# A change to a kernel

A Trainium2 kernel in Tile. Each change is traced through the code before it is run; then its result is given, and at the end why.

## The inputs

From the reference program:

~~~python
D_MODEL = 2048
BATCH = 1
SEQ = 256
DEPTH = 1
N_META = 16
POOL_WIDTH = D_MODEL
POOL_WINDOWS = (2, 4, 8, 16)
N_POOL_GROUPS = len(POOL_WINDOWS)
POOL_GROUP = POOL_WIDTH // N_POOL_GROUPS
CONV_WIDTH = D_MODEL
CONV_K = 3
N_BRANCHES = 2
FFN_HIDDEN = ((8 * D_MODEL // 3 + 255) // 256) * 256
IN_PROJ_WIDTH = POOL_WIDTH + 3 * CONV_WIDTH + N_BRANCHES * D_MODEL
EPS = 1e-6
kernel_name = "hybrid_pool_shortconv_gated_block"
_drawn_inputs = setup_inputs
def setup_inputs(seed: int = 0) -> dict:
    key = jax.random.key(seed)
    ks = jax.random.split(key, 16)
    f32 = jnp.float32
    nrm = lambda k, shape, scale: jax.random.normal(k, shape, f32) * scale
    return {
        "x": nrm(ks[0], (BATCH, SEQ, D_MODEL), 1.0),
        "meta_tokens": nrm(ks[1], (N_META, D_MODEL), 1.0),
        "norm_mix_g": 1.0 + nrm(ks[2], (D_MODEL,), 0.02),
        "w_in": nrm(ks[3], (D_MODEL, IN_PROJ_WIDTH), D_MODEL ** -0.5),
        "b_gate": nrm(ks[4], (N_BRANCHES * D_MODEL,), 0.02),
        "pool_w": nrm(ks[5], (N_POOL_GROUPS, POOL_GROUP, POOL_GROUP), POOL_GROUP ** -0.5),
        "pool_scale": 1.0 + nrm(ks[6], (POOL_WIDTH,), 0.02),
        "conv_w": nrm(ks[7], (CONV_K, CONV_WIDTH), CONV_K ** -0.5),
        "conv_out_w": nrm(ks[8], (CONV_WIDTH, D_MODEL), CONV_WIDTH ** -0.5),
        "w_o": nrm(ks[9], (D_MODEL, D_MODEL), D_MODEL ** -0.5),
        "norm_ffn_g": 1.0 + nrm(ks[10], (D_MODEL,), 0.02),
        "w_gate_up": nrm(ks[11], (D_MODEL, 2 * FFN_HIDDEN), D_MODEL ** -0.5),
        "w_down": nrm(ks[12], (FFN_HIDDEN, D_MODEL), FFN_HIDDEN ** -0.5),
        "norm_final_g": 1.0 + nrm(ks[13], (D_MODEL,), 0.02),
    }
def setup_inputs(seed=0):
    import zlib
    import numpy as np
    out = dict(_drawn_inputs(seed))
    spreads = {}
    factors = {'norm_mix_g': 2.862,
     'b_gate': 8.0,
     'pool_scale': 26.689,
     'norm_ffn_g': 14.405,
     'norm_final_g': 7.683}
    for name, (base, spread) in spreads.items():
        noise = np.random.default_rng([zlib.crc32(name.encode()), seed]).standard_normal(out[name].shape)
        drawn = base * np.exp(spread * noise) if base else spread * noise
        out[name] = __import__('jax').numpy.asarray(drawn.astype(out[name].dtype))
    for name, factor in factors.items():
        out[name] = (out[name] * factor).astype(out[name].dtype)
    return out
~~~

## The kernel

This version passes the check below.

~~~python
from contextlib import ExitStack
import concourse.bass as bass
import concourse.tile as tile
from concourse import mybir
from concourse._compat import with_exitstack
from concourse.masks import make_identity
F32 = mybir.dt.float32
F32R = mybir.dt.float32r
AF = mybir.ActivationFunctionType
ALU = mybir.AluOpType
PSUM = bass.MemoryType.PSUM
P = 128
D = 2048
KT = D // P
NMETA = 16
SEQ = 256
T = NMETA + SEQ
HALO = 2
NH = SEQ + HALO
WINDOWS = (2, 4, 8, 16)
GT = KT // len(WINDOWS)
FF = 5632
FT = FF // P
EPS = 1e-6
CH = 8
HEAD = CH // 2
LOADS_AHEAD = 4
SPLITS_AHEAD = 2
BW = 4
BC = BW * P
NC = D // BC
NB = SEQ // P
FC = FF // BC
C_GMIX, C_CONV, C_GFFN = 0, 16, 64
NCONST = 80
CPAD = 96
SPAD = 34
TPAD = 320
T0 = TPAD - T
@with_exitstack
def block_kernel(ctx: ExitStack, tc: tile.TileContext, xT, xn, gfin, consts, spread, weights, out):
    nc = tc.nc
    one = ctx.enter_context(tc.tile_pool(name="one", bufs=1))
    apool = ctx.enter_context(tc.tile_pool(name="apool", bufs=1))
    wraw = ctx.enter_context(tc.tile_pool(name="wraw", bufs=5))
    whi = ctx.enter_context(tc.tile_pool(name="whi", bufs=3))
    wlo = ctx.enter_context(tc.tile_pool(name="wlo", bufs=3))
    ps = ctx.enter_context(tc.tile_pool(name="ps", bufs=8, space=PSUM))
    scope = ExitStack()
    spool = scope.enter_context(tc.tile_pool(name="spool", bufs=KT))
    early = ExitStack()
    tmp = early.enter_context(tc.tile_pool(name="tmp", bufs=1))
    cst = one.tile([P, CPAD], F32, name="cst")
    xall = one.tile([P, KT, T], F32, name="xall", tag="stream")
    ones = one.tile([P, P], F32, name="ones")
    ident = one.tile([P, P], F32, name="ident")
    nc.scalar.dma_start(out=cst[:, :NCONST], in_=consts)
    nc.vector.memset(ones, 1.0)
    def col(base, j):
        return cst[:, base + j : base + j + 1]
    def bank():
        return ps.tile([P, 512], F32, name="acc")
    def ring(name, n=SEQ):
        return tmp.tile([P, n], F32, name=name, tag="ring", bufs=10)
    def keep(name, slot):
        return tmp.tile([P, NH], F32, name=name, tag=f"keep{slot}")
    dummy = bank()
    for _ in range(WARM):
        nc.tensor.matmul(out=dummy[:, :P], lhsT=ones, rhs=ones, start=True, stop=True)
    make_identity(nc, ident)
    raws, splits = {}, {}
    n_chunks = weights.shape[0]
    def load(c, eng=None, parts=1):
        raw = wraw.tile([P, CH * P], F32, name="raw")
        step = CH * P // parts
        for s in range(0, CH * P, step):
            (eng or nc.sync).dma_start(out=raw[:, s : s + step], in_=weights[c, :, s : s + step])
        raws[c] = raw
    def split_weights(c, parts=1):
        raw = raws.pop(c)
        hi = whi.tile([P, CH * P], F32R, name="hi")
        lo = wlo.tile([P, CH * P], F32R, name="lo")
        step = CH * P // parts
        for s in range(0, CH * P, step):
            q = slice(s, s + step)
            nc.scalar.copy(out=hi[:, q], in_=raw[:, q])
            nc.vector.tensor_tensor(out=lo[:, q], in0=raw[:, q], in1=hi[:, q], op=ALU.subtract)
        splits[c] = hi, lo
    state = {"tile": 0, "loaded": 0, "split": 0}
    def advance(c):
        while state["loaded"] < min(c + LOADS_AHEAD + 1, n_chunks):
            load(state["loaded"])
            state["loaded"] += 1
        while state["split"] < min(c + SPLITS_AHEAD + 1, n_chunks):
            split_weights(state["split"])
            state["split"] += 1
    def next_tile():
        c, i = divmod(state["tile"], CH)
        if i == 0:
            advance(c)
            splits.pop(c - 1, None)
        state["tile"] += 1
        hi, lo = splits[c]
        return hi[:, i * P : (i + 1) * P], lo[:, i * P : (i + 1) * P]
    def next_block():
        c, i = divmod(state["tile"], CH)
        assert i % BW == 0
        if i == 0:
            advance(c)
            splits.pop(c - 1, None)
        state["tile"] += BW
        hi, lo = splits[c]
        return hi[:, i * P : (i + BW) * P], lo[:, i * P : (i + BW) * P]
    def mm_rows(p, a, b, block, first, last):
        hi, lo = block
        t = slice(a.shape[-1] - SEQ + b * P, a.shape[-1] - SEQ + (b + 1) * P)
        nc.tensor.matmul(out=p, lhsT=a[:, 0, t], rhs=hi, start=first, stop=False)
        nc.tensor.matmul(out=p, lhsT=a[:, 0, t], rhs=lo, start=False, stop=False)
        nc.tensor.matmul(out=p, lhsT=a[:, 1, t], rhs=hi, start=False, stop=last)
    def rows(acts, held=0, n=None, before=None):
        ps_ = [bank() for _ in range(NB)]
        n = n or len(acts)
        for k in range(n - held):
            if before and k == n - BW:
                before()
            blk = next_block()
            for b in range(NB):
                mm_rows(ps_[b], acts[k], b, blk, k == 0, k == n - 1)
        kept = []
        for k in range(n - held, n):
            kept.append(next_block())
            mm_rows(ps_[0], acts[k], 0, kept[-1], k == 0, k == n - 1)
        for k, blk in zip(range(n - held, n), kept):
            mm_rows(ps_[1], acts[k], 1, blk, k == 0, k == n - 1)
        return ps_
    def mm_pair(p, a, off, first, last):
        hi, lo = next_tile()
        nc.tensor.matmul(out=p, lhsT=hi, rhs=a[:, :, off : off + SEQ], start=first, stop=False)
        nc.tensor.matmul(out=p[:, :SEQ], lhsT=lo, rhs=a[:, 0, off : off + SEQ], start=False, stop=last)
    def mm_flat(p, a, off, n, first, last):
        hi, lo = next_tile()
        p = p[:, :n]
        nc.tensor.matmul(out=p, lhsT=hi, rhs=a[:, 0, off : off + n], start=first, stop=False)
        nc.tensor.matmul(out=p, lhsT=hi, rhs=a[:, 1, off : off + n], start=False, stop=False)
        nc.tensor.matmul(out=p, lhsT=lo, rhs=a[:, 0, off : off + n], start=False, stop=last)
    def pair(rhs, off=0):
        p = bank()
        for i, a in enumerate(rhs):
            mm_pair(p, a, off, i == 0, i == len(rhs) - 1)
        return p
    def flat(rhs, off, n):
        p = bank()
        for i, a in enumerate(rhs):
            mm_flat(p, a, off, n, i == 0, i == len(rhs) - 1)
        return p
    def join(p):
        b = ring("b")
        nc.scalar.copy(out=b, in_=p[:, SEQ : 2 * SEQ])
        t = ring("t")
        nc.vector.tensor_tensor(out=t, in0=p[:, :SEQ], in1=b, op=ALU.add)
        return t
    def binary(o, a, b, op=ALU.mult):
        nc.vector.tensor_tensor(out=o, in0=a, in1=b, op=op)
        return o
    def split(dst, src, scale=None):
        n = src.shape[-1]
        hi, lo = dst[:, 0, :n], dst[:, 1, :n]
        if scale is None:
            nc.scalar.copy(out=hi, in_=src)
            nc.vector.tensor_tensor(out=lo, in0=src, in1=hi, op=ALU.subtract)
        else:
            nc.scalar.activation(out=hi, in_=src, func=AF.Copy, scale=scale)
            nc.vector.scalar_tensor_tensor(out=lo, in0=src, scalar=scale, in1=hi, op0=ALU.mult, op1=ALU.subtract)
        return dst[:, :, :n]
    def wide(src, scale):
        return split(spool.tile([P, 2, TPAD], F32R, name="xp")[:, :, T0:], src, scale)
    slots = {"a": 20, "b": 16, "x": 8}
    def slot(tag, shape, dt=F32):
        return apool.tile(shape, dt, name="act", tag=tag, bufs=slots[tag])
    def narrow(src, tag):
        return split(slot(tag, [P, 2, SEQ], F32R), src)
    def turn(src, c, make):
        for j in range(0, BW, 2):
            p = bank()
            for i in range(2):
                for b in range(NB):
                    q = i * SEQ + b * P
                    f = slice((j + i) * P, (j + i + 1) * P)
                    nc.tensor.transpose(out=p[:, q : q + P], in_=src[b][:, f], identity=ident)
            for i in range(2):
                make(c * BW + j + i, p[:, i * SEQ : (i + 1) * SEQ])
    def add_square(acc, src, first):
        if first:
            nc.scalar.activation(out=acc, in_=src, func=AF.Square)
            return
        sq = ring("sq", src.shape[-1])
        nc.scalar.activation(out=sq, in_=src, func=AF.Square)
        binary(acc, acc, sq, ALU.add)
    def rsqrt(r, ms, sd, y, y2, m2):
        nc.scalar.activation(out=sd, in_=ms, func=AF.Sqrt)
        nc.vector.reciprocal(out=y, in_=sd)
        nc.vector.tensor_tensor(out=y2, in0=y, in1=y, op=ALU.mult)
        nc.vector.scalar_tensor_tensor(out=m2, in0=ms, scalar=-0.5, in1=y2, op0=ALU.mult, op1=ALU.mult)
        nc.vector.scalar_tensor_tensor(out=r, in0=m2, scalar=1.5, in1=y, op0=ALU.add, op1=ALU.mult)
    def mean(o, p):
        nc.vector.tensor_scalar(out=o, in0=p, scalar1=1.0 / D, scalar2=EPS, op0=ALU.mult, op1=ALU.add)
    def rstd(acc, n, name):
        tot = bank()
        nc.tensor.matmul(out=tot[:, :n], lhsT=ones, rhs=acc, start=True, stop=True)
        ms = ring("ms", n)
        mean(ms, tot[:, :n])
        r = one.tile([P, n], F32, name=name)
        rsqrt(r, ms, ring("sd", n), ring("y", n), ring("y2", n), ring("m2", n))
        return r
    def square_sum(n, name):
        return one.tile([P, n], F32, name=name, tag="ssq")
    xsp = []
    heads = [bank() for _ in range(HEAD)]
    w0 = WINDOWS[0]
    for c in range(KT * HEAD // CH):
        k0 = c * CH // HEAD
        k1 = k0 + CH // HEAD
        parts = 2 if c == 0 else 1
        if c == 0:
            for k in range(k0, k1):
                nc.sync.dma_start(out=xall[:, k : k + 1, :], in_=xT[:, k : k + 1, :])
        else:
            nc.sync.dma_start(out=xall[:, k0:k1, :], in_=xT[:, k0:k1, :])
        load(c, nc.scalar if c == 0 else None, parts)
        state["loaded"] = c + 1
    for c in range(KT * HEAD // CH):
        k0 = c * CH // HEAD
        k1 = k0 + CH // HEAD
        xsp += [wide(xall[:, k, :], col(C_GMIX, k)) for k in range(k0, k1)]
        split_weights(c, 2 if c == 0 else 1)
        state["split"] = c + 1
        for k in range(k0, k1):
            for m in range(HEAD):
                cc, i = divmod(state["tile"], CH)
                state["tile"] += 1
                hi, lo = splits[cc]
                hi, lo = hi[:, i * P : (i + 1) * P], lo[:, i * P : (i + 1) * P]
                p, a, f, last = heads[m][:, : SEQ + w0], xsp[k], NMETA - w0, k == KT - 1
                nc.tensor.matmul(out=p, lhsT=hi, rhs=a[:, 0, f:], start=k == 0, stop=False)
                nc.tensor.matmul(out=p, lhsT=hi, rhs=a[:, 1, f:], start=False, stop=False)
                nc.tensor.matmul(out=p, lhsT=lo, rhs=a[:, 0, f:], start=False, stop=last)
    acc1 = square_sum(T, "acc1")
    for k in range(KT):
        add_square(acc1, xall[:, k, :], k == 0)
    pooled = []
    def pool(j, p, r):
        w = WINDOWS[j // GT]
        n = SEQ + w
        u = binary(ring("u", n), p[:, :n], r[:, T - n :])
        s, lo, d = u, 0, 1
        while d < w:
            nxt = ring("win", n)
            nc.vector.tensor_tensor(out=nxt[:, lo + d :], in0=s[:, lo + d :], in1=s[:, lo : n - d], op=ALU.add)
            s, lo, d = nxt, lo + d, 2 * d
        pl = ring("pl")
        nc.vector.scalar_tensor_tensor(out=pl, in0=s[:, w:], scalar=1.0 / w, in1=u[:, w:],
                                       op0=ALU.mult, op1=ALU.subtract)
        pooled.append(narrow(pl, "a"))
    w = WINDOWS[HEAD // GT]
    p = flat(xsp, NMETA - w, SEQ + w)
    r1 = rstd(acc1, T, "r1")
    for j in range(HEAD):
        pool(j, heads[j], r1)
    pool(HEAD, p, r1)
    for j in range(HEAD + 1, KT):
        w = WINDOWS[j // GT]
        pool(j, flat(xsp, NMETA - w, SEQ + w), r1)
    rh, rs = r1[:, T - NH :], r1[:, NMETA:]
    zs = []
    for j in range(KT):
        gc = binary(keep("gc", 0), flat(xsp, NMETA - HALO, NH)[:, :NH], rh)
        v = binary(ring("v", NH), flat(xsp, NMETA - HALO, NH)[:, :NH], rh)
        q = binary(ring("q", NH), gc, v)
        y = ring("c0")
        nc.scalar.activation(out=y, in_=q[:, :SEQ], func=AF.Copy, scale=col(C_CONV, j))
        for i in (1, 2):
            o = ring("c1") if i == 1 else keep("cv", 1)[:, :SEQ]
            nc.vector.scalar_tensor_tensor(out=o, in0=q[:, i : i + SEQ], scalar=col(C_CONV + i * KT, j), in1=y,
                                           op0=ALU.mult, op1=ALU.add)
            y = o
        g = binary(ring("g"), join(pair(xsp, NMETA)), rs)
        zs.append(narrow(binary(ring("z"), g, y), "b"))
    r1p = one.tile([P, NB], F32, name="r1p")
    p = bank()
    for b in range(NB):
        t = slice(NMETA + b * P, NMETA + (b + 1) * P)
        nc.tensor.transpose(out=p[:, b * P : (b + 1) * P], in_=r1[:, t], identity=ident)
    for b in range(NB):
        nc.vector.tensor_copy(out=r1p[:, b : b + 1], in_=p[:, b * P : b * P + 1])
    early.close()
    tmr = scope.enter_context(tc.tile_pool(name="tmr", bufs=1))
    ss, s_rows = [], {}
    def turn_s(c):
        turn(s_rows.pop(c), c, lambda j, p: ss.append(narrow(p, "a")))
    def gates(bias):
        gs = []
        for b, p in enumerate(rows(xsp)):
            g = slot("x", [P, BC])
            nc.vector.scalar_tensor_tensor(out=g, in0=p, scalar=r1p[:, b : b + 1], in1=bias, op0=ALU.mult, op1=ALU.add)
            nc.scalar.activation(out=g, in_=g, func=AF.Sigmoid)
            gs.append(g)
        return gs
    for c in range(NC):
        sp = tmr.tile([P, 3, BC], F32, name="sp", tag="sp", bufs=2)
        nc.gpsimd.dma_start(out=sp, in_=spread[:, :, c * BC : (c + 1) * BC])
        ga = gates(sp[:, 0, :])
        for g in ga:
            binary(g, g, sp[:, 2, :])
        if c > 0:
            turn_s(c - 1)
        gb = gates(sp[:, 1, :])
        for b, p in enumerate(rows(pooled[c * GT : (c + 1) * GT])):
            binary(ga[b], p, ga[b])
        for b, p in enumerate(rows(zs)):
            binary(gb[b], p, gb[b])
            binary(gb[b], gb[b], ga[b], ALU.add)
        s_rows[c] = gb
    scope.close()
    hpool = scope.enter_context(tc.tile_pool(name="hpool", bufs=KT))
    tmr = scope.enter_context(tc.tile_pool(name="tmr", bufs=1))
    hn = one.tile([P, NB, D], F32, name="hn", tag="stream")
    nc.gpsimd.dma_start(out=hn, in_=xn)
    sq2 = one.tile([P, NB, NC], F32, name="sq2")
    r2 = one.tile([P, NB], F32, name="r2")
    hsp = []
    def turn_h(c):
        turn([hn[:, b, c * BC : (c + 1) * BC] for b in range(NB)], c,
             lambda j, p: hsp.append(split(hpool.tile([P, 2, SEQ], F32R, name="hp"), p, col(C_GFFN, j))))
    for c in range(NC):
        for b, p in enumerate(rows(ss, n=KT, before=(lambda: turn_s(NC - 1)) if c == 0 else None)):
            h = hn[:, b, c * BC : (c + 1) * BC]
            binary(h, p, h, ALU.add)
            junk = tmr.tile([P, BC], F32, name="junk", tag="row", bufs=4)
            nc.scalar.activation(out=junk, in_=h, func=AF.Square, accum_out=sq2[:, b, c : c + 1])
        if c > 0:
            turn_h(c - 1)
    st2 = one.tile([P, NB, SPAD], F32, name="st2")
    for b in range(NB):
        ms, sd, y, y2, m2 = [st2[:, b, i : i + 1] for i in range(5)]
        binary(ms, sq2[:, b, 0:1], sq2[:, b, 1:2], ALU.add)
        binary(ms, ms, sq2[:, b, 2:3], ALU.add)
        binary(ms, ms, sq2[:, b, 3:4], ALU.add)
        mean(ms, ms)
        rsqrt(r2[:, b : b + 1], ms, sd, y, y2, m2)
    acts, a_rows = [], {}
    def turn_a(c):
        order = [t for t in slots for _ in range(slots[t])]
        turn(a_rows.pop(c), c, lambda j, p: acts.append(narrow(p, order[j])))
    for c in range(FC):
        gs = []
        for b, p in enumerate(rows(hsp, n=KT, before=(lambda: turn_h(NC - 1)) if c == 0 else None)):
            r = r2[:, b : b + 1]
            g = tmr.tile([P, BC], F32, name="gs", tag="row", bufs=4)
            nc.scalar.activation(out=g, in_=p, func=AF.Sigmoid, scale=r)
            nc.vector.scalar_tensor_tensor(out=g, in0=p, scalar=r, in1=g, op0=ALU.mult, op1=ALU.mult)
            gs.append(g)
        if c > 0:
            turn_a(c - 1)
        for b, p in enumerate(rows(hsp)):
            nc.vector.scalar_tensor_tensor(out=gs[b], in0=p, scalar=r2[:, b : b + 1], in1=gs[b], op0=ALU.mult, op1=ALU.mult)
        a_rows[c] = gs
    first = rows(acts, n=FT, before=lambda: turn_a(FC - 1))
    scope.close()
    fin = ctx.enter_context(tc.tile_pool(name="fin", bufs=1))
    gf = fin.tile([P, D], F32, name="gf")
    nc.gpsimd.dma_start(out=gf, in_=gfin)
    hg = fin.tile([P, NB, D], F32, name="hg")
    junk = fin.tile([P, BC], F32, name="junk")
    part = fin.tile([P, NB, NC], F32, name="part")
    base = fin.tile([P, NB], F32, name="base")
    st = fin.tile([P, NB, 6], F32, name="st")
    preload = fin.tile([P, 1], F32, name="preload")
    for c in range(NC):
        q = slice(c * BC, (c + 1) * BC)
        last = c == NC - 1
        for b, p in enumerate(first if c == 0 else rows(acts, HELD if last else 0)):
            h = hn[:, b, q]
            binary(h, p, h, ALU.add)
            nc.scalar.activation(out=junk, in_=h, func=AF.Square, accum_out=part[:, b, c : c + 1])
            (nc.vector if last else nc.gpsimd).tensor_tensor(out=hg[:, b, q], in0=h, in1=gf[:, q], op=ALU.mult)
            if c == 0 and b == 1:
                nc.scalar.activation(out=preload, in_=ones[:, 0:1], func=AF.Sqrt)
            if c == NC - 2:
                s = base[:, b : b + 1]
                binary(s, part[:, b, 0:1], part[:, b, 1:2], ALU.add)
                binary(s, s, part[:, b, 2:3], ALU.add)
                mean(s, s)
            if last:
                ms, sd, y, y2, m2, r = [st[:, b, i : i + 1] for i in range(6)]
                nc.vector.scalar_tensor_tensor(out=ms, in0=part[:, b, c : c + 1], scalar=1.0 / D, in1=base[:, b : b + 1],
                                               op0=ALU.mult, op1=ALU.add)
                rsqrt(r, ms, sd, y, y2, m2)
                o, half = hg[:, b, :], D // 2
                nc.vector.tensor_scalar(out=o[:, :half], in0=o[:, :half], scalar1=r, scalar2=None, op0=ALU.mult)
                nc.sync.dma_start(out=out[b * P : (b + 1) * P, :half], in_=o[:, :half])
                nc.scalar.activation(out=o[:, half:], in_=o[:, half:], func=AF.Copy, scale=r)
                nc.scalar.dma_start(out=out[b * P : (b + 1) * P, half:], in_=o[:, half:])
HELD = 6
WARM = 12
def tiles_of(w):
    import numpy as np
    k, m = w.shape
    return np.asarray(w).reshape(k // P, P, m // P, P).transpose(2, 0, 1, 3)
def by_rows(t):
    m, k = t.shape[:2]
    return t.reshape(m // BW, BW, k, P, P).transpose(0, 2, 1, 3, 4)
def stream_of(w_in, pool_w, conv_out_w, w_o, w_gate_up, w_down):
    import numpy as np
    wi = tiles_of(w_in)
    wp = np.concatenate([tiles_of(g) for g in np.asarray(pool_w)])
    wc, wo, wg, wd = (tiles_of(w) for w in (conv_out_w, w_o, w_gate_up, w_down))
    rows = [wi[:HEAD].transpose(1, 0, 2, 3)] + [wi[j] for j in range(HEAD, KT)]
    for j in range(KT):
        rows += [wi[2 * KT + j], wi[3 * KT + j], wi[KT + j]]
    for c in range(NC):
        j, k = c * BW, (c + 1) * BW
        rows += [by_rows(w[j:k]) for w in (wi[4 * KT : 5 * KT], wi[5 * KT :], wp, wc)]
    rows += [by_rows(wo)]
    for c in range(FC):
        j, k = c * BW, (c + 1) * BW
        rows += [by_rows(wg[j:k]), by_rows(wg[FT + j : FT + k])]
    rows += [by_rows(wd)]
    total = sum(r.size for r in rows) // (P * P)
    out = np.empty((total // CH, P, CH, P), wi.dtype)
    flat, i = out.transpose(0, 2, 1, 3), 0
    for r in rows:
        for t in r.reshape(-1, P, P):
            flat[i // CH, i % CH] = t
            i += 1
    return out.reshape(total // CH, P, CH * P)
def kernel(x, meta_tokens, norm_mix_g, w_in, b_gate, pool_w, pool_scale, conv_w, conv_out_w, w_o,
           norm_ffn_g, w_gate_up, w_down, norm_final_g):
    import numpy as np
    import concourse.bacc as bacc
    from concourse.bass_utils import run_bass_kernel_spmd
    def cols(v):
        return np.asarray(v).reshape(-1, P).T
    seq = np.concatenate([np.asarray(meta_tokens), np.asarray(x)[0]], axis=0)
    arrays = {
        "xT": np.ascontiguousarray(seq.reshape(T, KT, P).transpose(2, 1, 0)),
        "xn": np.ascontiguousarray(np.asarray(x)[0].reshape(NB, P, D).transpose(1, 0, 2)),
        "gfin": np.ascontiguousarray(np.broadcast_to(np.asarray(norm_final_g), (P, D))),
        "consts": np.ascontiguousarray(np.concatenate(
            [cols(v) for v in (norm_mix_g, conv_w, norm_ffn_g)], axis=1)),
        "spread": np.ascontiguousarray(np.broadcast_to(
            np.concatenate([np.asarray(b_gate), np.asarray(pool_scale)]).reshape(1, 3, D), (P, 3, D))),
        "weights": stream_of(w_in, pool_w, conv_out_w, w_o, w_gate_up, w_down),
    }
    nc = bacc.Bacc("TRN2", target_bir_lowering=False, num_devices=1)
    args = [nc.dram_tensor(n, v.shape, mybir.dt.from_np(v.dtype), kind="ExternalInput").ap()
            for n, v in arrays.items()]
    args.append(nc.dram_tensor("out", (SEQ, D), F32, kind="ExternalOutput").ap())
    with tile.TileContext(nc) as tc:
        block_kernel(tc, *args)
    r = run_bass_kernel_spmd(nc, [arrays], core_ids=[0])
    return r.results[0]["out"].reshape(1, SEQ, D)
~~~

## The check

Each version is built for the chip and then run in the instruction-level simulator with its race detector on. The run must end, and the outputs must be finite and agree with the reference within bounds. A version can fail by a data race, a semaphore race, a deadlock, NaN or inf, wrong values, a read of memory that it has not written, or a refusal by the build. The simulator fills memory that was never written with NaN and refuses most reads of bytes that still belong to an earlier tile. Tile gives a tile its slot at its first write; tiles of one tag take their slots in the order in which the code first writes them, while other ready work may be reordered; a deadlock over slots is found when the kernel is built.

## Change 1, to the kernel above

~~~diff
--- before.py
+++ after.py
@@ -24,8 +24,8 @@
 EPS = 1e-6
 CH = 8
 HEAD = CH // 2
-LOADS_AHEAD = 4
-SPLITS_AHEAD = 2
+RAWS = 5
+RING = 3
 BW = 4
 BC = BW * P
 NC = D // BC
@@ -42,11 +42,12 @@
     nc = tc.nc
     one = ctx.enter_context(tc.tile_pool(name="one", bufs=1))
     apool = ctx.enter_context(tc.tile_pool(name="apool", bufs=1))
-    wraw = ctx.enter_context(tc.tile_pool(name="wraw", bufs=5))
-    whi = ctx.enter_context(tc.tile_pool(name="whi", bufs=3))
-    wlo = ctx.enter_context(tc.tile_pool(name="wlo", bufs=3))
-    ps = ctx.enter_context(tc.tile_pool(name="ps", bufs=8, space=PSUM))
+    wraw = ctx.enter_context(tc.tile_pool(name="wraw", bufs=RAWS))
+    whi = ctx.enter_context(tc.tile_pool(name="whi", bufs=RING))
+    wlo = ctx.enter_context(tc.tile_pool(name="wlo", bufs=RING))
+    ps = ctx.enter_context(tc.tile_pool(name="ps", bufs=4, space=PSUM))
     scope = ExitStack()
+    bpool = scope.enter_context(tc.tile_pool(name="bpool", bufs=KT))
     spool = scope.enter_context(tc.tile_pool(name="spool", bufs=KT))
     early = ExitStack()
     tmp = early.enter_context(tc.tile_pool(name="tmp", bufs=1))
@@ -58,8 +59,12 @@
     nc.vector.memset(ones, 1.0)
     def col(base, j):
         return cst[:, base + j : base + j + 1]
-    def bank():
-        return ps.tile([P, 512], F32, name="acc")
+    state = {"tile": 0, "loaded": 0, "cut": 0, "ready": 0, "bank": 0}
+    def bank(tag=None):
+        if tag is None:
+            tag = "qc"[state["bank"] % 2]
+            state["bank"] += 1
+        return ps.tile([P, 512], F32, name="acc", tag=tag, bufs=4)
     def ring(name, n=SEQ):
         return tmp.tile([P, n], F32, name=name, tag="ring", bufs=10)
     def keep(name, slot):
@@ -68,7 +73,7 @@
     for _ in range(WARM):
         nc.tensor.matmul(out=dummy[:, :P], lhsT=ones, rhs=ones, start=True, stop=True)
     make_identity(nc, ident)
-    raws, splits = {}, {}
+    raws = {}
     n_chunks = weights.shape[0]
     def load(c, eng=None, parts=1):
         raw = wraw.tile([P, CH * P], F32, name="raw")
@@ -76,29 +81,62 @@
         for s in range(0, CH * P, step):
             (eng or nc.sync).dma_start(out=raw[:, s : s + step], in_=weights[c, :, s : s + step])
         raws[c] = raw
-    def split_weights(c, parts=1):
-        raw = raws.pop(c)
-        hi = whi.tile([P, CH * P], F32R, name="hi")
-        lo = wlo.tile([P, CH * P], F32R, name="lo")
-        step = CH * P // parts
-        for s in range(0, CH * P, step):
-            q = slice(s, s + step)
-            nc.scalar.copy(out=hi[:, q], in_=raw[:, q])
-            nc.vector.tensor_tensor(out=lo[:, q], in0=raw[:, q], in1=hi[:, q], op=ALU.subtract)
-        splits[c] = hi, lo
-    state = {"tile": 0, "loaded": 0, "split": 0}
-    def advance(c):
-        while state["loaded"] < min(c + LOADS_AHEAD + 1, n_chunks):
-            load(state["loaded"])
-            state["loaded"] += 1
-        while state["split"] < min(c + SPLITS_AHEAD + 1, n_chunks):
-            split_weights(state["split"])
-            state["split"] += 1
+    jobs, held_tiles, splits = job_list(n_chunks), [], {}
+    homes = [(whi, wlo)]
+    def part(j):
+        used = [sum(1 for _, h in held_tiles if h == i) for i in range(len(homes))]
+        i = used.index(min(used))
+        assert used[i] < RING
+        held_tiles.append((j, i))
+        return (homes[i][0].tile([P, CH * P], F32R, name="hi"), homes[i][1].tile([P, CH * P], F32R, name="lo"))
+    def cut(hi, lo, raw):
+        nc.scalar.copy(out=hi, in_=raw)
+        nc.vector.tensor_tensor(out=lo, in0=raw, in1=hi, op=ALU.subtract)
+    def split_weights(j, parts=1):
+        kind, c = jobs[j]
+        if kind == 1:
+            raw = raws.pop(c)
+            hi, lo = part(j)
+            step = CH * P // parts
+            for s in range(0, CH * P, step):
+                q = slice(s, s + step)
+                cut(hi[:, q], lo[:, q], raw[:, q])
+            splits[j] = hi, lo
+        else:
+            r0, r1_ = raws.pop(c), raws.pop(c + 1)
+            b12, b11, b22, b21 = r0[:, :BC], r0[:, BC:], r1_[:, :BC], r1_[:, BC:]
+            ta = sums.tile([P, 2 * BC], F32, name="ta")
+            td = sums.tile([P, 2 * BC], F32, name="td")
+            (ah, al), (bh, bl), (ch, cl), (dh, dl) = [part(j) for _ in range(4)]
+            nc.vector.tensor_tensor(out=ta[:, :BC], in0=b11, in1=b12, op=ALU.add)
+            cut(bh[:, :BC], bl[:, :BC], b11)
+            nc.vector.tensor_tensor(out=ta[:, BC:], in0=b12, in1=b22, op=ALU.add)
+            nc.vector.tensor_tensor(out=td[:, :BC], in0=ta[:, :BC], in1=b22, op=ALU.add)
+            nc.vector.tensor_tensor(out=td[:, BC:], in0=td[:, :BC], in1=b21, op=ALU.add)
+            cut(ah, al, ta)
+            cut(dh, dl, td)
+            cut(ch, cl, r1_)
+            splits[j] = {"b11": (bh[:, :BC], bl[:, :BC]),
+                         "t1": (ah[:, :BC], al[:, :BC]), "t3": (ah[:, BC:], al[:, BC:]),
+                         "t2": (dh[:, :BC], dl[:, :BC]), "t4": (dh[:, BC:], dl[:, BC:]),
+                         "b22": (ch[:, :BC], cl[:, :BC]), "b21": (ch[:, BC:], cl[:, BC:])}
+        state["ready"] = j + 1
+        state["cut"] = c + (1 if kind == 1 else 2)
+    def advance(j):
+        held_tiles[:] = [h for h in held_tiles if h[0] >= j]
+        splits.pop(j - 1, None)
+        while True:
+            while state["loaded"] < min(state["cut"] + RAWS, n_chunks):
+                load(state["loaded"])
+                state["loaded"] += 1
+            r = state["ready"]
+            if r == len(jobs) or len(held_tiles) + jobs[r][0] > RING * len(homes):
+                return
+            split_weights(r)
     def next_tile():
         c, i = divmod(state["tile"], CH)
         if i == 0:
             advance(c)
-            splits.pop(c - 1, None)
         state["tile"] += 1
         hi, lo = splits[c]
         return hi[:, i * P : (i + 1) * P], lo[:, i * P : (i + 1) * P]
@@ -107,7 +145,6 @@
         assert i % BW == 0
         if i == 0:
             advance(c)
-            splits.pop(c - 1, None)
         state["tile"] += BW
         hi, lo = splits[c]
         return hi[:, i * P : (i + BW) * P], lo[:, i * P : (i + BW) * P]
@@ -174,21 +211,44 @@
         return dst[:, :, :n]
     def wide(src, scale):
         return split(spool.tile([P, 2, TPAD], F32R, name="xp")[:, :, T0:], src, scale)
-    slots = {"a": 20, "b": 16, "x": 8}
+    slots = {"a": 20, "x": 8}
     def slot(tag, shape, dt=F32):
+        if tag == "b":
+            return bpool.tile(shape, dt, name="zact")
         return apool.tile(shape, dt, name="act", tag=tag, bufs=slots[tag])
     def narrow(src, tag):
         return split(slot(tag, [P, 2, SEQ], F32R), src)
-    def turn(src, c, make):
+    def turn(src, make, tag=None):
         for j in range(0, BW, 2):
-            p = bank()
+            p = bank(tag)
             for i in range(2):
                 for b in range(NB):
                     q = i * SEQ + b * P
-                    f = slice((j + i) * P, (j + i + 1) * P)
-                    nc.tensor.transpose(out=p[:, q : q + P], in_=src[b][:, f], identity=ident)
-            for i in range(2):
-                make(c * BW + j + i, p[:, i * SEQ : (i + 1) * SEQ])
+                    nc.tensor.transpose(out=p[:, q : q + P], in_=src[b][:, (j + i) * P : (j + i + 1) * P], identity=ident)
+            make(j // 2, p)
+    def pair_forms(p, tile_of, strassen, g=(None, None)):
+        if not strassen:
+            t = [split(tile_of([P, 2, SEQ]), p[:, i * SEQ : (i + 1) * SEQ], g[i]) for i in range(2)]
+            return {f"a{b + 1}{i + 1}": (t[i][:, 0, b * P : (b + 1) * P], t[i][:, 1, b * P : (b + 1) * P])
+                    for i in range(2) for b in range(NB)}
+        f = tmr.tile([P, 8, P], F32, name="f", tag="f", bufs=1)
+        pv = p.rearrange("p (i b t) -> p i b t", i=2, b=NB)
+        for i, dst in enumerate((f[:, 0:8:7, :], f[:, 1:3, :])):
+            if g[i] is None:
+                nc.scalar.copy(out=dst, in_=pv[:, i])
+            else:
+                nc.scalar.activation(out=dst, in_=pv[:, i], func=AF.Copy, scale=g[i])
+        binary(f[:, 3], f[:, 7], f[:, 2], ALU.subtract)
+        binary(f[:, 5], f[:, 0], f[:, 7], ALU.subtract)
+        binary(f[:, 4], f[:, 3], f[:, 0], ALU.subtract)
+        binary(f[:, 6], f[:, 1], f[:, 4], ALU.add)
+        forms = {}
+        for h in range(2):
+            hi, lo = tile_of([P, 4, P]), tile_of([P, 4, P])
+            cut(hi, lo, f[:, 4 * h : 4 * h + 4, :])
+            for i in range(4):
+                forms[FORMS[4 * h + i]] = (hi[:, i, :], lo[:, i, :])
+        return forms
     def add_square(acc, src, first):
         if first:
             nc.scalar.activation(out=acc, in_=src, func=AF.Square)
@@ -232,8 +292,8 @@
         k0 = c * CH // HEAD
         k1 = k0 + CH // HEAD
         xsp += [wide(xall[:, k, :], col(C_GMIX, k)) for k in range(k0, k1)]
+        held_tiles.clear()
         split_weights(c, 2 if c == 0 else 1)
-        state["split"] = c + 1
         for k in range(k0, k1):
             for m in range(HEAD):
                 cc, i = divmod(state["tile"], CH)
@@ -296,7 +356,9 @@
     tmr = scope.enter_context(tc.tile_pool(name="tmr", bufs=1))
     ss, s_rows = [], {}
     def turn_s(c):
-        turn(s_rows.pop(c), c, lambda j, p: ss.append(narrow(p, "a")))
+        def make(m, p):
+            ss.extend(narrow(p[:, i * SEQ : (i + 1) * SEQ], "a") for i in range(2))
+        turn(s_rows.pop(c), make)
     def gates(bias):
         gs = []
         for b, p in enumerate(rows(xsp)):
@@ -321,78 +383,165 @@
             binary(gb[b], gb[b], ga[b], ALU.add)
         s_rows[c] = gb
     scope.close()
-    hpool = scope.enter_context(tc.tile_pool(name="hpool", bufs=KT))
+    homes.append(tuple(scope.enter_context(tc.tile_pool(name=n, bufs=RING)) for n in ("whi2", "wlo2")))
+    sums = scope.enter_context(tc.tile_pool(name="sums", bufs=1))
     tmr = scope.enter_context(tc.tile_pool(name="tmr", bufs=1))
+    after = ExitStack()
+    hpool = after.enter_context(tc.tile_pool(name="hpool", bufs=2 * KT // 2 + 2 * STRASSEN))
     hn = one.tile([P, NB, D], F32, name="hn", tag="stream")
     nc.gpsimd.dma_start(out=hn, in_=xn)
     sq2 = one.tile([P, NB, NC], F32, name="sq2")
-    r2 = one.tile([P, NB], F32, name="r2")
-    hsp = []
-    def turn_h(c):
-        turn([hn[:, b, c * BC : (c + 1) * BC] for b in range(NB)], c,
-             lambda j, p: hsp.append(split(hpool.tile([P, 2, SEQ], F32R, name="hp"), p, col(C_GFFN, j))))
+    st2 = one.tile([P, NB, SPAD], F32, name="st2")
+    hf, h_rows = {}, {}
+    def h_rows_of(c):
+        h_rows[c] = []
+        for b in range(NB):
+            r = slot("x", [P, BC])
+            nc.scalar.activation(out=r, in_=hn[:, b, c * BC : (c + 1) * BC], func=AF.Copy, scale=st2[:, b, 1:2])
+            h_rows[c].append(r)
+    def turn_h(c, tag=None):
+        def make(m, p):
+            m += 2 * c
+            hf[m] = pair_forms(p, lambda shape: hpool.tile(shape, F32R, name="hp"), m < STRASSEN,
+                               [col(C_GFFN, 2 * m + i) for i in range(2)])
+        turn(h_rows.pop(c), make, tag)
+    def early_turns():
+        for c in range(NC - 1):
+            h_rows_of(c)
+            turn_h(c)
     for c in range(NC):
-        for b, p in enumerate(rows(ss, n=KT, before=(lambda: turn_s(NC - 1)) if c == 0 else None)):
+        before = {0: lambda: turn_s(NC - 1), NC - 1: early_turns}.get(c)
+        for b, p in enumerate(rows(ss, n=KT, before=before)):
             h = hn[:, b, c * BC : (c + 1) * BC]
             binary(h, p, h, ALU.add)
-            junk = tmr.tile([P, BC], F32, name="junk", tag="row", bufs=4)
+            junk = tmr.tile([P, BC], F32, name="junk", tag="row", bufs=2)
             nc.scalar.activation(out=junk, in_=h, func=AF.Square, accum_out=sq2[:, b, c : c + 1])
-        if c > 0:
-            turn_h(c - 1)
-    st2 = one.tile([P, NB, SPAD], F32, name="st2")
+        if c == NC - 2:
+            for b in range(NB):
+                ms, s, sd = [st2[:, b, i : i + 1] for i in range(3)]
+                binary(ms, sq2[:, b, 0:1], sq2[:, b, 1:2], ALU.add)
+                binary(ms, ms, sq2[:, b, 2:3], ALU.add)
+                mean(sd, ms)
+                nc.scalar.activation(out=sd, in_=sd, func=AF.Sqrt)
+                nc.vector.reciprocal(out=s, in_=sd)
+    h_rows_of(NC - 1)
     for b in range(NB):
-        ms, sd, y, y2, m2 = [st2[:, b, i : i + 1] for i in range(5)]
-        binary(ms, sq2[:, b, 0:1], sq2[:, b, 1:2], ALU.add)
-        binary(ms, ms, sq2[:, b, 2:3], ALU.add)
+        ms, s, sd, rest, r, y, y2, m2, sq = [st2[:, b, i : i + 1] for i in range(9)]
         binary(ms, ms, sq2[:, b, 3:4], ALU.add)
         mean(ms, ms)
-        rsqrt(r2[:, b : b + 1], ms, sd, y, y2, m2)
-    acts, a_rows = [], {}
-    def turn_a(c):
-        order = [t for t in slots for _ in range(slots[t])]
-        turn(a_rows.pop(c), c, lambda j, p: acts.append(narrow(p, order[j])))
-    for c in range(FC):
-        gs = []
-        for b, p in enumerate(rows(hsp, n=KT, before=(lambda: turn_h(NC - 1)) if c == 0 else None)):
-            r = r2[:, b : b + 1]
-            g = tmr.tile([P, BC], F32, name="gs", tag="row", bufs=4)
-            nc.scalar.activation(out=g, in_=p, func=AF.Sigmoid, scale=r)
-            nc.vector.scalar_tensor_tensor(out=g, in0=p, scalar=r, in1=g, op0=ALU.mult, op1=ALU.mult)
-            gs.append(g)
-        if c > 0:
-            turn_a(c - 1)
-        for b, p in enumerate(rows(hsp)):
-            nc.vector.scalar_tensor_tensor(out=gs[b], in0=p, scalar=r2[:, b : b + 1], in1=gs[b], op0=ALU.mult, op1=ALU.mult)
-        a_rows[c] = gs
-    first = rows(acts, n=FT, before=lambda: turn_a(FC - 1))
-    scope.close()
-    fin = ctx.enter_context(tc.tile_pool(name="fin", bufs=1))
-    gf = fin.tile([P, D], F32, name="gf")
-    nc.gpsimd.dma_start(out=gf, in_=gfin)
-    hg = fin.tile([P, NB, D], F32, name="hg")
-    junk = fin.tile([P, BC], F32, name="junk")
-    part = fin.tile([P, NB, NC], F32, name="part")
-    base = fin.tile([P, NB], F32, name="base")
-    st = fin.tile([P, NB, 6], F32, name="st")
-    preload = fin.tile([P, 1], F32, name="preload")
-    for c in range(NC):
-        q = slice(c * BC, (c + 1) * BC)
-        last = c == NC - 1
-        for b, p in enumerate(first if c == 0 else rows(acts, HELD if last else 0)):
-            h = hn[:, b, q]
-            binary(h, p, h, ALU.add)
-            nc.scalar.activation(out=junk, in_=h, func=AF.Square, accum_out=part[:, b, c : c + 1])
-            (nc.vector if last else nc.gpsimd).tensor_tensor(out=hg[:, b, q], in0=h, in1=gf[:, q], op=ALU.mult)
-            if c == 0 and b == 1:
+        rsqrt(r, ms, sq, y, y2, m2)
+        binary(rest, s, sd)
+        nc.vector.tensor_scalar(out=rest, in0=rest, scalar1=-1.0, scalar2=2.0, op0=ALU.mult, op1=ALU.add)
+        binary(rest, rest, sd)
+        binary(rest, rest, r)
+    state["job"] = state["tile"] // CH
+    def take():
+        j = state["job"]
+        advance(j)
+        state["job"] += 1
+        return splits[j]
+    def mm3(p, a, w, first, last):
+        (ah, al), (wh, wl) = a, w
+        nc.tensor.matmul(out=p, lhsT=ah, rhs=wh, start=first, stop=False)
+        nc.tensor.matmul(out=p, lhsT=ah, rhs=wl, start=False, stop=False)
+        nc.tensor.matmul(out=p, lhsT=al, rhs=wh, start=False, stop=last)
+    def group(forms, plan, late, held=0):
+        plain = {k: bank("c") for k in ("11", "12", "21", "22")}
+        prods = {k: bank("q") for k in ("p1", "p5", "p6", "p7")}
+        banks = {**plain, **prods}
+        count = {k: 0 for k in banks}
+        n_s = sum(s for _, s in plan)
+        total = {k: n_s for k in prods}
+        total.update({k: 2 * (len(plan) - n_s) + (n_s if k != "22" else 0) for k in plain})
+        def add(key, a, w):
+            count[key] += 1
+            mm3(banks[key], a, w, count[key] == 1, count[key] == total[key])
+        def plain_step(f, k, w, keys):
+            for key in keys:
+                b, c = int(key[0]), int(key[1]) - 1
+                add(key, f[f"a{b}{k + 1}"], [x[:, c * BC : (c + 1) * BC] for x in w])
+        extra, kept = None, []
+        for i, (m, s) in enumerate(plan):
+            if m in late:
+                late.pop(m)()
+            if s:
+                w = take()
+                for key, a, b in UNIT:
+                    add(key, forms[m][a], w[b])
+            else:
+                for k in range(2):
+                    w = take()
+                    if i < len(plan) - held:
+                        plain_step(forms[m], k, w, ("11", "12", "21", "22"))
+                    else:
+                        kept.append((forms[m], k, w))
+            if s and all(not x for _, x in plan[i + 1 :]):
+                e = {k: slot("x", [P, BC]) for k in plain}
+                nc.scalar.copy(out=e["11"], in_=prods["p1"])
+                binary(e["12"], prods["p6"], e["11"], ALU.add)
+                binary(e["21"], prods["p7"], e["12"], ALU.add)
+                binary(e["12"], prods["p5"], e["12"], ALU.subtract)
+                binary(e["22"], prods["p5"], e["21"], ALU.subtract)
+                extra = e
+        return plain, extra, kept, plain_step
+    a_rows = {}
+    def turn_a(c, af, m0):
+        def make(m, p):
+            af[m0 + m] = pair_forms(p, lambda shape: slot(next(order), shape, F32R), m0 + m < STRASSEN)
+        order = af["order"]
+        turn(a_rows.pop(c), make, "q")
+    def gate_up(c, late):
+        plain, e, _, _ = group(hf, plan_of(KT // 2), late)
+        rest = [st2[:, b, 3:4] for b in range(NB)]
+        out_ = []
+        for b in range(NB):
+            g, u = e[f"{b + 1}1"], e[f"{b + 1}2"]
+            binary(g, plain[f"{b + 1}1"], g, ALU.add)
+            sg = tmr.tile([P, BC], F32, name="sg", tag="row", bufs=2)
+            nc.scalar.activation(out=sg, in_=g, func=AF.Sigmoid, scale=rest[b])
+            binary(u, plain[f"{b + 1}2"], u, ALU.add)
+            nc.vector.scalar_tensor_tensor(out=g, in0=g, scalar=rest[b], in1=sg, op0=ALU.mult, op1=ALU.mult)
+            nc.vector.scalar_tensor_tensor(out=g, in0=u, scalar=rest[b], in1=g, op0=ALU.mult, op1=ALU.mult)
+            out_.append(g)
+        a_rows[c] = out_
+    c = 0
+    tail = {}
+    for ci, n in enumerate(CHUNKS):
+        af = {"order": iter(["a"] * slots["a"])}
+        for i in range(n):
+            late = {}
+            if c == 0:
+                late[KT // 2 - 2] = lambda: turn_h(NC - 1, "q")
+            elif i > 0:
+                late[KT // 2 - 3] = lambda c=c, i=i: turn_a(c - 1, af, 2 * (i - 1))
+            gate_up(c, late)
+            c += 1
+        last = ci == len(CHUNKS) - 1
+        if last:
+            after.close()
+            fin = scope.enter_context(tc.tile_pool(name="fin", bufs=1))
+            gf = fin.tile([P, D], F32, name="gf")
+            nc.gpsimd.dma_start(out=gf, in_=gfin)
+            hg = fin.tile([P, NB, D], F32, name="hg")
+            junk = fin.tile([P, BC], F32, name="junk")
+            sq = fin.tile([P, NB, NC], F32, name="sq")
+            st = fin.tile([P, NB, 7], F32, name="st")
+            preload = fin.tile([P, 1], F32, name="preload")
+        def finish(b, cb):
+            h, q = hn[:, b, cb * BC : (cb + 1) * BC], slice(cb * BC, (cb + 1) * BC)
+            nc.scalar.activation(out=junk, in_=h, func=AF.Square, accum_out=sq[:, b, cb : cb + 1])
+            nc.vector.tensor_tensor(out=hg[:, b, q], in0=h, in1=gf[:, q], op=ALU.mult)
+            base, ms, sd, y, y2, m2, r = [st[:, b, i : i + 1] for i in range(7)]
+            if cb == 0:
                 nc.scalar.activation(out=preload, in_=ones[:, 0:1], func=AF.Sqrt)
-            if c == NC - 2:
-                s = base[:, b : b + 1]
-                binary(s, part[:, b, 0:1], part[:, b, 1:2], ALU.add)
-                binary(s, s, part[:, b, 2:3], ALU.add)
-                mean(s, s)
-            if last:
-                ms, sd, y, y2, m2, r = [st[:, b, i : i + 1] for i in range(6)]
-                nc.vector.scalar_tensor_tensor(out=ms, in0=part[:, b, c : c + 1], scalar=1.0 / D, in1=base[:, b : b + 1],
+            elif cb == 1:
+                binary(base, sq[:, b, 0:1], sq[:, b, 1:2], ALU.add)
+                mean(base, base)
+            elif cb < NC - 1:
+                nc.vector.scalar_tensor_tensor(out=base, in0=sq[:, b, cb : cb + 1], scalar=1.0 / D, in1=base,
+                                               op0=ALU.mult, op1=ALU.add)
+            else:
+                nc.vector.scalar_tensor_tensor(out=ms, in0=sq[:, b, cb : cb + 1], scalar=1.0 / D, in1=base,
                                                op0=ALU.mult, op1=ALU.add)
                 rsqrt(r, ms, sd, y, y2, m2)
                 o, half = hg[:, b, :], D // 2
@@ -400,12 +549,58 @@
                 nc.sync.dma_start(out=out[b * P : (b + 1) * P, :half], in_=o[:, :half])
                 nc.scalar.activation(out=o[:, half:], in_=o[:, half:], func=AF.Copy, scale=r)
                 nc.scalar.dma_start(out=out[b * P : (b + 1) * P, half:], in_=o[:, half:])
-HELD = 6
+        for g in range(NC // 2):
+            late = {2 * n - 2: lambda: turn_a(c - 1, af, 2 * (n - 1))} if g == 0 else {}
+            ends = last and g == NC // 2 - 1
+            plain, e, kept, step = group(af, plan_of(2 * n), late, HELD if ends else 0)
+            keys = [f"{b + 1}{i + 1}" for b in range(NB) for i in range(2)]
+            for key in keys:
+                b, cb = int(key[0]) - 1, 2 * g + int(key[1]) - 1
+                h = hn[:, b, cb * BC : (cb + 1) * BC]
+                binary(h, h, e[key], ALU.add)
+            for key in keys:
+                b, cb = int(key[0]) - 1, 2 * g + int(key[1]) - 1
+                h = hn[:, b, cb * BC : (cb + 1) * BC]
+                for f, k, w in kept:
+                    step(f, k, w, (key,))
+                binary(h, plain[key], h, ALU.add)
+                if last:
+                    finish(b, cb)
+    scope.close()
+HELD = 2
+STRASSEN = 2
+CHUNKS = (4, 4, 3)
+FORMS = ("a11", "a12", "a22", "s1", "s2", "s3", "s4", "a21")
+UNIT = (("p1", "a11", "b11"), ("p5", "s1", "t1"), ("p6", "s2", "t2"), ("p7", "s3", "t3"),
+        ("11", "a12", "b21"), ("12", "s4", "b22"), ("21", "a22", "t4"))
 WARM = 12
 def tiles_of(w):
     import numpy as np
     k, m = w.shape
     return np.asarray(w).reshape(k // P, P, m // P, P).transpose(2, 0, 1, 3)
+def plan_of(n):
+    plain = list(range(STRASSEN, n))
+    plan = []
+    for m in range(STRASSEN):
+        plan.append((m, True))
+        plan += [(plain.pop(0), False) for _ in range(2)]
+    return plan + [(m, False) for m in plain]
+def groups():
+    c = 0
+    for n in CHUNKS:
+        for i in range(n):
+            yield True, c + i, KT // 2, 0
+        for g in range(NC // 2):
+            yield False, c, 2 * n, g
+        c += n
+def job_list(n_chunks):
+    tail = [s for _, _, n, _ in groups() for _, s in plan_of(n)]
+    c = n_chunks - 2 * len(tail)
+    jobs = [(1, i) for i in range(c)]
+    for s in tail:
+        jobs += [(4, c)] if s else [(1, c), (1, c + 1)]
+        c += 2
+    return jobs
 def by_rows(t):
     m, k = t.shape[:2]
     return t.reshape(m // BW, BW, k, P, P).transpose(0, 2, 1, 3, 4)
@@ -421,10 +616,15 @@
         j, k = c * BW, (c + 1) * BW
         rows += [by_rows(w[j:k]) for w in (wi[4 * KT : 5 * KT], wi[5 * KT :], wp, wc)]
     rows += [by_rows(wo)]
-    for c in range(FC):
-        j, k = c * BW, (c + 1) * BW
-        rows += [by_rows(wg[j:k]), by_rows(wg[FT + j : FT + k])]
-    rows += [by_rows(wd)]
+    for up, c, n, g in groups():
+        if up:
+            w, k0, c1, c2 = wg, 0, c * BW, FT + c * BW
+        else:
+            w, k0, c1, c2 = wd, c * BW, 2 * g * BW, (2 * g + 1) * BW
+        for m, s in plan_of(n):
+            for k in (k0 + 2 * m, k0 + 2 * m + 1):
+                blocks = [w[c1 : c1 + BW, k], w[c2 : c2 + BW, k]]
+                rows += blocks[::-1] if s else blocks
     total = sum(r.size for r in rows) // (P * P)
     out = np.empty((total // CH, P, CH, P), wi.dtype)
     flat, i = out.transpose(0, 2, 1, 3), 0
~~~

### Trace

1. The diff, in order.
- Constants: `RAWS = 5`, `RING = 3`.
- Pools: PSUM `bufs=4`, two tags `"q"` and `"c"`, new `bpool`; `bank(tag)` alternates tags.
- Weights: `part`, `cut`, a job-indexed `split_weights`, and `advance` with `held_tiles` and `homes`.
- Activations: tag `"b"` moves to `bpool`; `turn` passes a whole bank; new `pair_forms`.
- `held_tiles.clear()` in the heads loop; `turn_s` rewritten.
- After the branches: pools `whi2`, `wlo2`, `sums`, `tmr`, `hpool`; early normalisation by `s`, corrected by `rest`.
- `group`, `gate_up` and chunked down projection; `finish`; new stream order on the host.

2. PSUM. Each tag has `bufs=4` of one 2 KiB tile, so 8 banks. `dummy` takes q, the heads c, q, c, q, the next `flat` q, `tot` c: at most three c banks live beside the heads. `rows` holds one of each tag while a nested `turn` takes others. `group` takes four c and four q. Does `turn_a(..., "q")` starve? It runs at m=5 (gate) or m=2n-2 (down); the plan is 0S, 2, 3, 1S, 4, 5..., and the products are read out at index 3. The q banks are already drained in code order.

3. SBUF. First phase: the 16 tiles of 2048 B move from `apool` to `bpool`, so no growth. Second phase: `one` about 21,330; `apool` 28×2048 = 57,344; `wraw` 20,480; `whi`+`wlo` 24,576; second homes 24,576; `sums` 8,192; `tmr` 2×2048 + 4096 = 8,192; `hpool` 20×2048 = 40,960. Sum about 205,650 B, against about 208 KiB usable (the Trainium skill, SBUF page). The margin is 7 KB. `fin` (about 27 KB) replaces `hpool`. `after` was entered last and closes first, so the stack order holds.

4. Job counts. Tiles before the tail: 64 + 192 + 768 + 832 + 256 = 2112, 264 chunks. Tail steps: 11×8 + (8+8+6)×2 = 132, two chunks each, 264. `job_list` gives c = 528 - 264 = 264, and `state["job"] = state["tile"] // CH` is 264. Host and kernel agree.

5. Weight slots. Heads loop: the list is cleared, one entry per trip, home 0. At `advance(8)`: cut is 8, loads 8 to 12, split 8, load 13, split 9, load 14, split 10, load 15; three held, return. Load 13 follows split 8, which reads raw 8, so five raws suffice. At `advance(263)` two homes give 6: held 1, job 264 of kind 4 makes 5, the next plain job 6. Can the assertion trip? The minimum of two counts totalling under 6 is under 3, so no. At the first trip of any job j not yet split, held is 0 and 4 fits. Raws c and c+1 are loaded since loaded reaches cut+5.

6. Do held weights at the end block a split? `HELD = 2` keeps m=4 and 5, four jobs, the last four. At `advance` of the preceding kind 4 job, two of them are split (4+1+1=6); the next call splits the other two, into slots freed by the kind 4 job's matmuls, which precede the kept reads. No later split exists.

7. First-write order. `part` creates a, b, c, d but the code writes b, a, d, c; slots come at first write and the total is within 3 per home. `bh` has only `[:, :BC]` written and only that is read. `ta` and `td` have one slot each; their readers (`cut`) are issued before the next job's writes.

8. Product algebra. Chunks hold `[b12|b11]` and `[b22|b21]`, because the host reverses blocks for `s`; `r0[:, :BC]` as b12 matches. t1=b11+b12, t3=b12+b22, t2=t1+b22, t4=t2+b21; s1=a21-a22, s3=a11-a21, s2=s1-a11, s4=a12+s2. This is Winograd's form with signs moved. Then C11=p1+a12·b21; C12=p5-(p1+p6)+s4·b22; C21=p1+p6+p7+a22·t4; C22=p5-(p1+p6+p7). The `extra` block computes exactly these: `e["12"]` is p6+p1 when `e["21"]` reads it, then becomes p5 minus it. Bank "22" gets no Strassen product, and `total` excludes it, so its start and stop are right. Each bank has one group, its first matmul starting it.

9. Forms. `pv[:, 0]` holds tokens b=0,1 of k tile 0, written to f indices 0 and 7 (`0:8:7`), a11 and a21. `pv[:, 1]` goes to 1 and 2, a12 and a22. `FORMS` lists a11, a12, a22, s1, s2, s3, s4, a21, which matches. All eight f blocks are written before either `cut`. PSUM is read by ScalarE in this branch, and each DVE op elsewhere has one PSUM input. `p.rearrange` and the stepped slice are access-pattern operations of the kind the language offers.

10. Activation slots. `hpool`: 2×4 + 6×2 = 20, equal to its bufs. Tag "a" for n=4: 20 of 20, and `order` has 20 entries; n=3 uses 16. The next chunk's first `turn_a` comes at its gate i=1, after both down groups of the last chunk. Earlier: pooled 16 plus ss 4 make 20, with four pooled read before each further four. Tag "x": in gate c, the two of c-1 that `a_rows` keeps and four new, 6 of 8; `turn_a(c-1)` follows the e writes and precedes the next e. At c=0, two h rows plus four. In down g=0, two plus four. So the tag fits without waiting on later code.

11. Late turns. `turn_h(NC-1, "q")` at m=6 makes hf[6] and hf[7]. `turn_a(c-1, af, 2*(i-1))` at m=5 makes that gate's pair. The down g=0 turn at m=2n-2 makes the last two pairs just before use; `c` is not changed before the call. Every form is written before reading.

12. Norm. s is a reciprocal of the root over three column blocks, computed at c=2 and used by `early_turns` in c=3. Then rest = r·sd·(2 - s·sd), so r/s. Gate and up both use rest. `sq2[:, b, 3:4]` is written before `ms` adds it. Columns 0 to 8 of st2 fit in `SPAD = 34`.

13. Finish. Keys run 11, 12, 21, 22, so cb 0 and 1 before 2 and 3 per b; base is set at cb=1, extended at 2, used at 3. hg is complete for each b before scaling. hn receives e and plain once per group over three chunks, and `k0 = c*BW` matches the chunk's pairs. `gf` is loaded into released `hpool` bytes after hf's last reader, ordered by Tile.

14. Weighing. No place gave a failure. The riskiest new access is the shared weight ring across two homes with kind 4 jobs; the line `len(held_tiles) + jobs[r][0] > RING * len(homes)` closes it. Residual doubt lies in accuracy of the Strassen sums (hi/lo splitting keeps them near fp32) and in builder checks of the strided forms. The forecast is that the version passes.

Verdict before the run: it passes the check (chance of passing: 80 in 100).

### Result

The version passed the check.

## Why change 1 passed

A near version deadlocked:

~~~text
DeadlockException: Deadlock detected!
Tile hi_7629 (needed by I-7639, InstTensorCopy from kernel.py::93) is waiting for a slot of tag 'hi' (without tag= or offset=, a tile's tag is its name) of pool 'whi2' (bufs=3); all of that tag's slots are held by hi_7509, hi_7527, hi_7545.
Tile acc_7575 (needed by I-7576, InstMatmult from kernel.py::227) is waiting for a slot of tag 'c' of pool 'ps' (bufs=4); all of that tag's slots are held by acc_7328, acc_7329, acc_7330, acc_7331.
[cut]
~~~

From that version to this one:

~~~diff
--- before.py
+++ after.py
@@ -400,10 +400,10 @@
             nc.scalar.activation(out=r, in_=hn[:, b, c * BC : (c + 1) * BC], func=AF.Copy, scale=st2[:, b, 1:2])
             h_rows[c].append(r)
-    def turn_h(c):
+    def turn_h(c, tag=None):
         def make(m, p):
             m += 2 * c
             hf[m] = pair_forms(p, lambda shape: hpool.tile(shape, F32R, name="hp"), m < STRASSEN,
                                [col(C_GFFN, 2 * m + i) for i in range(2)])
-        turn(h_rows.pop(c), make)
+        turn(h_rows.pop(c), make, tag)
     def early_turns():
         for c in range(NC - 1):
@@ -512,5 +512,5 @@
             late = {}
             if c == 0:
-                late[KT // 2 - 2] = lambda: turn_h(NC - 1)
+                late[KT // 2 - 2] = lambda: turn_h(NC - 1, "q")
             elif i > 0:
                 late[KT // 2 - 3] = lambda c=c, i=i: turn_a(c - 1, af, 2 * (i - 1))
~~~

The place most easily broken is PSUM. `group` takes all four "c" banks for its plain sums and all four "q" banks for its products. The plain sums are read only after `group` returns, while a late turn runs inside it and needs two banks.

`late[KT // 2 - 2] = lambda: turn_h(NC - 1, "q")` keeps this right. At m=6 the last Strassen step (plan index 3) has passed, and the `e` copies have read all four products. The "q" slots therefore depend on nothing later.

The near version called `turn_h(NC - 1)` with no tag. `bank()` then alternates `"qc"`, so one of the turn's two consecutive banks is a "c". In its message acc_7575 waits for tag 'c', held by acc_7328 to acc_7331: line 227 is the transpose in `turn`, so this is a turn bank behind the four plain sums. Those cannot finish without `hf[6]` and `hf[7]`, which that turn makes. hi_7629's wait is likely downstream, with weight tiles held for matmuls stuck behind the cycle.

The deciding rule comes from the code and the message: a slot must not wait for a tile whose last reader needs the new tile. The untagged turns inside `rows` are safe, because `rows` holds only one bank of each tag.

On a chip. No chip run of this version is shown, and a pass in the simulator leaves that open.

The trace in hindsight. Step 2 decided it: four "c" and four "q" banks per group, the "q" products drained at index 3. It tested only `turn_a`; step 11 quotes `turn_h(NC-1, "q")` at m=6 without tying the tag to the banks.

Step 2 is false in "the next `flat` q, `tot` c": `dummy` and the heads use calls 0 to 4, so `flat` is call 5, "c", and `tot` call 6, "q".

Step 5 is false in "held 1, job 264 of kind 4 makes 5": at `advance(262)` two are held and 2+4=6 fits, so job 264 is split there; `advance(263)` starts with 5 held.

The pass settles, in the simulator, the doubts over Strassen accuracy and strided forms.

To carry over. When work is inserted inside a span that holds every slot of a PSUM tag until a later read, check which tag its banks take, and that those slots were released by reads that do not need the inserted work.
